# Fox sample paging: per-batch bias spreading moved to the GpSimd DMA queue, and the order of two sync-queue load stages exchanged

A Trainium2 kernel in raw Bass, reviewed for correctness before it was run.

## The reference

~~~python
import jax, jax.numpy as jnp
from jax import lax
import numpy as np
D_MODEL = 1024
BATCH = 1
SEQ = 1024
DEPTH = 1
DEC_BATCH = 8
DEC_SEQ = 8
PAST_LEN = 2048
PAGE_SIZE = 128
HEAD_DIM = 64
N_FOX_HEADS = 8
DIL_PATTERNS = ((128, 1), (512, 4), (2048, 16))
DIL_HEADS_PER_GROUP = 4
N_DIL_HEADS = DIL_HEADS_PER_GROUP * len(DIL_PATTERNS)
W_FOX = N_FOX_HEADS * HEAD_DIM
W_DIL = N_DIL_HEADS * HEAD_DIM
W_DIL_OUT = DIL_HEADS_PER_GROUP * HEAD_DIM
IN_SIZES = (W_FOX, W_FOX, W_FOX, N_FOX_HEADS, W_DIL, W_DIL, W_DIL, D_MODEL, D_MODEL)
D_IN = sum(IN_SIZES)
N_MEM = 256
N_XHEADS = 4
XHEAD_DIM = D_MODEL // N_XHEADS
D_FF = 2816
CONV_W = 3
ROPE_THETA = 10000.0
RMS_EPS = 1e-6
Q_BLOCK = 128
FGATE_BIAS_MEAN = 3.0
kernel_name = 'fox_dilated_gated_hybrid_step'
def rmsnorm(x, g):
    x32 = x.astype(jnp.float32)
    y = x32 * lax.rsqrt(jnp.mean(x32 * x32, axis=-1, keepdims=True) + RMS_EPS)
    return y.astype(x.dtype) * g
def split_heads(t, n_heads):
    return t.reshape(t.shape[0], t.shape[1], n_heads, HEAD_DIM)
def rope(x, pos):
    half = HEAD_DIM // 2
    inv_freq = ROPE_THETA ** (-jnp.arange(half, dtype=jnp.float32) / half)
    ang = pos.astype(jnp.float32)[:, None] * inv_freq[None, :]
    cos = jnp.cos(ang)[:, None, :]
    sin = jnp.sin(ang)[:, None, :]
    x32 = x.astype(jnp.float32)
    x1, x2 = x32[..., :half], x32[..., half:]
    return jnp.concatenate([x1 * cos - x2 * sin, x2 * cos + x1 * sin], axis=-1).astype(x.dtype)
def mixer_inputs(xn, pos, w_in, b_fgate):
    z = xn @ w_in
    cuts = []
    acc = 0
    for n in IN_SIZES[:-1]:
        acc += n
        cuts.append(acc)
    fq, fk, fv, fz, dq, dk, dv, gate_fox, gate_dil = jnp.split(z, cuts, axis=-1)
    logf = jax.nn.log_sigmoid(fz.astype(jnp.float32) + b_fgate.astype(jnp.float32))
    dq = rope(split_heads(dq, N_DIL_HEADS), pos)
    dk = rope(split_heads(dk, N_DIL_HEADS), pos)
    return (split_heads(fq, N_FOX_HEADS), split_heads(fk, N_FOX_HEADS), split_heads(fv, N_FOX_HEADS),
            logf, dq, dk, split_heads(dv, N_DIL_HEADS), gate_fox, gate_dil)
def fox_prompt(q, k, v, logf):
    B, S, H, dh = q.shape
    nb = S // Q_BLOCK
    c = jnp.cumsum(logf, axis=1)
    c_keys = c.transpose(0, 2, 1)
    kpos = jnp.arange(S)
    q_blocks = q.reshape(B, nb, Q_BLOCK, H, dh).transpose(1, 0, 2, 3, 4)
    c_blocks = c.reshape(B, nb, Q_BLOCK, H).transpose(1, 0, 3, 2)
    def block(args):
        qb, cb, bi = args
        s = jnp.einsum('bqhd,bkhd->bhqk', qb, k).astype(jnp.float32) * (dh ** -0.5)
        s = s + cb[..., None] - c_keys[:, :, None, :]
        qpos = bi * Q_BLOCK + jnp.arange(Q_BLOCK)
        s = jnp.where(kpos[None, None, None, :] <= qpos[None, None, :, None], s, -jnp.inf)
        p = jax.nn.softmax(s, axis=-1)
        return jnp.einsum('bhqk,bkhd->bqhd', p.astype(v.dtype), v)
    o = lax.map(block, (q_blocks, c_blocks, jnp.arange(nb)))
    return o.transpose(1, 0, 2, 3, 4).reshape(B, S, H, dh)
def fox_sample(q, k_new, v_new, logf_new, kv_past, logf_past):
    P = kv_past.shape[1]
    T = q.shape[1]
    dh = q.shape[-1]
    k_all = jnp.concatenate([kv_past[:, :, 0], k_new.astype(kv_past.dtype)], axis=1)
    v_all = jnp.concatenate([kv_past[:, :, 1], v_new.astype(kv_past.dtype)], axis=1)
    c = jnp.cumsum(jnp.concatenate([logf_past.astype(jnp.float32), logf_new], axis=1), axis=1)
    c_q = c[:, P:]
    s = jnp.einsum('bqhd,bkhd->bhqk', q, k_all).astype(jnp.float32) * (dh ** -0.5)
    s = s + c_q.transpose(0, 2, 1)[..., None] - c.transpose(0, 2, 1)[:, :, None, :]
    mask = jnp.arange(P + T)[None, :] <= (P + jnp.arange(T))[:, None]
    s = jnp.where(mask[None, None], s, -jnp.inf)
    p = jax.nn.softmax(s, axis=-1)
    return jnp.einsum('bhqk,bkhd->bqhd', p.astype(v_all.dtype), v_all)
def band_attn(q, k, v, n_back):
    N, L, H, dh = q.shape
    blk = n_back
    nb = -(-L // blk)
    pad = nb * blk - L
    qb = jnp.pad(q, ((0, 0), (0, pad), (0, 0), (0, 0))).reshape(N, nb, blk, H, dh)
    kp = jnp.pad(k, ((0, 0), (blk, pad), (0, 0), (0, 0))).reshape(N, nb + 1, blk, H, dh)
    vp = jnp.pad(v, ((0, 0), (blk, pad), (0, 0), (0, 0))).reshape(N, nb + 1, blk, H, dh)
    kw = jnp.concatenate([kp[:, :-1], kp[:, 1:]], axis=2)
    vw = jnp.concatenate([vp[:, :-1], vp[:, 1:]], axis=2)
    s = jnp.einsum('ncqhd,nckhd->nchqk', qb, kw).astype(jnp.float32) * (dh ** -0.5)
    qi = jnp.arange(blk)[:, None]
    kj = jnp.arange(2 * blk)[None, :]
    dist = blk + qi - kj
    key_sub = (jnp.arange(nb)[:, None, None] - 1) * blk + kj[None]
    valid = (dist >= 0) & (dist <= n_back) & (key_sub >= 0)
    s = jnp.where(valid[None, :, None], s, -jnp.inf)
    lse = jax.nn.logsumexp(s, axis=-1)
    p = jnp.exp(s - lse[..., None])
    o = jnp.einsum('nchqk,nckhd->ncqhd', p.astype(vw.dtype), vw).reshape(N, nb * blk, H, dh)[:, :L]
    lse = lse.transpose(0, 1, 3, 2).reshape(N, nb * blk, H)[:, :L]
    return o, lse
def dil_group_prompt(q, k, v, window, dilation):
    B, S, H, dh = q.shape
    L = S // dilation
    def to_sub(t):
        return t.reshape(B, L, dilation, H, dh).transpose(0, 2, 1, 3, 4).reshape(B * dilation, L, H, dh)
    o, lse = band_attn(to_sub(q), to_sub(k), to_sub(v), window // dilation)
    o = o.reshape(B, dilation, L, H, dh).transpose(0, 2, 1, 3, 4).reshape(B, S, H, dh)
    lse = lse.reshape(B, dilation, L, H).transpose(0, 2, 1, 3).reshape(B, S, H)
    return o, lse
def dil_group_sample(q, k_new, v_new, buf_kv, window, dilation):
    Lb = buf_kv.shape[1]
    T = q.shape[1]
    dh = q.shape[-1]
    k_all = jnp.concatenate([buf_kv[:, :, 0], k_new.astype(buf_kv.dtype)], axis=1)
    v_all = jnp.concatenate([buf_kv[:, :, 1], v_new.astype(buf_kv.dtype)], axis=1)
    n_steps = window // dilation
    idx = Lb + jnp.arange(T)[:, None] - dilation * jnp.arange(n_steps + 1)[None, :]
    valid = idx >= 0
    idx = jnp.maximum(idx, 0)
    kg = k_all[:, idx]
    vg = v_all[:, idx]
    s = jnp.einsum('bthd,btjhd->bhtj', q, kg).astype(jnp.float32) * (dh ** -0.5)
    s = jnp.where(valid[None, None], s, -jnp.inf)
    lse = jax.nn.logsumexp(s, axis=-1)
    p = jnp.exp(s - lse[..., None])
    o = jnp.einsum('bhtj,btjhd->bthd', p.astype(vg.dtype), vg)
    new_buf = jnp.stack([k_all[:, T:], v_all[:, T:]], axis=2)
    return o, lse.transpose(0, 2, 1), new_buf
def mix_by_denominator(outs, lses):
    w = jax.nn.softmax(jnp.stack(lses, axis=0), axis=0)
    o = jnp.sum(w[..., None] * jnp.stack(outs, axis=0).astype(jnp.float32), axis=0)
    return o.astype(outs[0].dtype)
def mixer_merge(o_fox, o_dil, gate_fox, gate_dil, w_br_fox, w_br_dil, w_mix_out):
    B, S = o_fox.shape[0], o_fox.shape[1]
    y_fox = o_fox.reshape(B, S, W_FOX) @ w_br_fox
    y_dil = o_dil.reshape(B, S, W_DIL_OUT) @ w_br_dil
    merged = jax.nn.sigmoid(gate_fox) * y_fox + jax.nn.sigmoid(gate_dil) * y_dil
    return merged @ w_mix_out
def memory_kv(mem, g_mem, w_xkv):
    B, M = mem.shape[0], mem.shape[1]
    return (rmsnorm(mem, g_mem) @ w_xkv).reshape(B, M, 2, N_XHEADS, XHEAD_DIM)
def cross_attn(xn, mem_kv, w_xq, w_xo):
    B, S, _ = xn.shape
    q = (xn @ w_xq).reshape(B, S, N_XHEADS, XHEAD_DIM)
    s = jnp.einsum('bqhd,bkhd->bhqk', q, mem_kv[:, :, 0].astype(q.dtype)).astype(jnp.float32) * (XHEAD_DIM ** -0.5)
    p = jax.nn.softmax(s, axis=-1)
    o = jnp.einsum('bhqk,bkhd->bqhd', p.astype(q.dtype), mem_kv[:, :, 1].astype(q.dtype))
    return o.reshape(B, S, D_MODEL) @ w_xo
def conv_ffn(xn, conv_buf, w_up, w_conv, b_conv, w_down):
    S = xn.shape[1]
    u = xn @ w_up
    up = jnp.concatenate([conv_buf.astype(u.dtype), u], axis=1)
    h = b_conv + sum(w_conv[i] * up[:, i:i + S] for i in range(CONV_W))
    gate, val = jnp.split(h, 2, axis=-1)
    out = (jax.nn.gelu(gate) * val) @ w_down
    return out, up[:, S:]
def setup_inputs(seed: int = 0) -> dict:
    key = jax.random.key(seed)
    ks = jax.random.split(key, 32)
    f32 = jnp.float32
    def nrm(k, shape, scale=1.0):
        return scale * jax.random.normal(k, shape, f32)
    n_pages = PAST_LEN // PAGE_SIZE
    n_used = DEC_BATCH * n_pages
    n_pool = n_used + max(1, n_used // 4)
    page_table = jax.random.permutation(ks[5], n_pool)[:n_used].reshape(DEC_BATCH, n_pages).astype(jnp.int32)
    win_shape = lambda w: (DEPTH, DEC_BATCH, min(w, PAST_LEN), 2, DIL_HEADS_PER_GROUP, HEAD_DIM)
    return {
        'x_prompt': nrm(ks[0], (BATCH, SEQ, D_MODEL)),
        'x_sample': nrm(ks[1], (DEC_BATCH, DEC_SEQ, D_MODEL)),
        'mem_prompt': nrm(ks[2], (BATCH, N_MEM, D_MODEL)),
        'cache_fox_kv': nrm(ks[3], (n_pool, DEPTH, PAGE_SIZE, 2, N_FOX_HEADS, HEAD_DIM)),
        'cache_fox_logf': jax.nn.log_sigmoid(FGATE_BIAS_MEAN + nrm(ks[4], (n_pool, DEPTH, PAGE_SIZE, N_FOX_HEADS))),
        'page_table': page_table,
        'cache_win128_kv': nrm(ks[6], win_shape(DIL_PATTERNS[0][0])),
        'cache_win512_kv': nrm(ks[7], win_shape(DIL_PATTERNS[1][0])),
        'cache_win2048_kv': nrm(ks[8], win_shape(DIL_PATTERNS[2][0])),
        'cache_mem_kv': nrm(ks[9], (DEPTH, DEC_BATCH, N_MEM, 2, N_XHEADS, XHEAD_DIM)),
        'cache_ffn_conv': nrm(ks[10], (DEPTH, DEC_BATCH, CONV_W - 1, 2 * D_FF)),
        'g_mix': 1.0 + nrm(ks[11], (DEPTH, D_MODEL), 0.02),
        'w_in': nrm(ks[12], (DEPTH, D_MODEL, D_IN), D_MODEL ** -0.5),
        'b_fgate': FGATE_BIAS_MEAN + nrm(ks[13], (DEPTH, N_FOX_HEADS), 0.5),
        'w_br_fox': nrm(ks[14], (DEPTH, W_FOX, D_MODEL), W_FOX ** -0.5),
        'w_br_dil': nrm(ks[15], (DEPTH, W_DIL_OUT, D_MODEL), W_DIL_OUT ** -0.5),
        'w_mix_out': nrm(ks[16], (DEPTH, D_MODEL, D_MODEL), D_MODEL ** -0.5),
        'g_xattn': 1.0 + nrm(ks[17], (DEPTH, D_MODEL), 0.02),
        'g_mem': 1.0 + nrm(ks[18], (DEPTH, D_MODEL), 0.02),
        'w_xq': nrm(ks[19], (DEPTH, D_MODEL, D_MODEL), D_MODEL ** -0.5),
        'w_xkv': nrm(ks[20], (DEPTH, D_MODEL, 2 * D_MODEL), D_MODEL ** -0.5),
        'w_xo': nrm(ks[21], (DEPTH, D_MODEL, D_MODEL), D_MODEL ** -0.5),
        'g_ffn': 1.0 + nrm(ks[22], (DEPTH, D_MODEL), 0.02),
        'w_up': nrm(ks[23], (DEPTH, D_MODEL, 2 * D_FF), D_MODEL ** -0.5),
        'w_conv': nrm(ks[24], (DEPTH, CONV_W, 2 * D_FF), CONV_W ** -0.5),
        'b_conv': nrm(ks[25], (DEPTH, 2 * D_FF), 0.02),
        'w_down': nrm(ks[26], (DEPTH, D_FF, D_MODEL), D_FF ** -0.5),
        'g_final': 1.0 + nrm(ks[27], (D_MODEL,), 0.02),
    }
def reference(x_prompt, x_sample, mem_prompt, cache_fox_kv, cache_fox_logf, page_table,
              cache_win128_kv, cache_win512_kv, cache_win2048_kv, cache_mem_kv, cache_ffn_conv,
              g_mix, w_in, b_fgate, w_br_fox, w_br_dil, w_mix_out,
              g_xattn, g_mem, w_xq, w_xkv, w_xo,
              g_ffn, w_up, w_conv, b_conv, w_down, g_final):
    B, S, _ = x_prompt.shape
    Bd, T, _ = x_sample.shape
    P = page_table.shape[1] * PAGE_SIZE
    pos_p = jnp.arange(S)
    pos_s = P + jnp.arange(T)
    win_caches = (cache_win128_kv, cache_win512_kv, cache_win2048_kv)
    fox_kv_p, fox_lf_p, fox_kv_s, fox_lf_s = [], [], [], []
    win_p = [[] for _ in DIL_PATTERNS]
    win_s = [[] for _ in DIL_PATTERNS]
    mem_p, conv_p, conv_s = [], [], []
    xp = x_prompt
    xs = x_sample
    for l in range(DEPTH):
        xn = rmsnorm(xp, g_mix[l])
        fq, fk, fv, flf, dq, dk, dv, gf, gd = mixer_inputs(xn, pos_p, w_in[l], b_fgate[l])
        o_fox = fox_prompt(fq, fk, fv, flf)
        outs, lses = [], []
        for g, (win, dil) in enumerate(DIL_PATTERNS):
            hs = slice(g * DIL_HEADS_PER_GROUP, (g + 1) * DIL_HEADS_PER_GROUP)
            o, lse = dil_group_prompt(dq[:, :, hs], dk[:, :, hs], dv[:, :, hs], win, dil)
            outs.append(o)
            lses.append(lse)
            lw = min(win, S)
            win_p[g].append(jnp.stack([dk[:, S - lw:, hs], dv[:, S - lw:, hs]], axis=2))
        o_dil = mix_by_denominator(outs, lses)
        xp = xp + mixer_merge(o_fox, o_dil, gf, gd, w_br_fox[l], w_br_dil[l], w_mix_out[l])
        fox_kv_p.append(jnp.stack([fk, fv], axis=2))
        fox_lf_p.append(flf)
        mkv = memory_kv(mem_prompt, g_mem[l], w_xkv[l])
        xp = xp + cross_attn(rmsnorm(xp, g_xattn[l]), mkv, w_xq[l], w_xo[l])
        mem_p.append(mkv)
        ff, cb = conv_ffn(rmsnorm(xp, g_ffn[l]), jnp.zeros((B, CONV_W - 1, 2 * D_FF), xp.dtype),
                          w_up[l], w_conv[l], b_conv[l], w_down[l])
        xp = xp + ff
        conv_p.append(cb)
        xn = rmsnorm(xs, g_mix[l])
        fq, fk, fv, flf, dq, dk, dv, gf, gd = mixer_inputs(xn, pos_s, w_in[l], b_fgate[l])
        kv_past = cache_fox_kv[page_table, l].reshape(Bd, P, 2, N_FOX_HEADS, HEAD_DIM)
        lf_past = cache_fox_logf[page_table, l].reshape(Bd, P, N_FOX_HEADS)
        o_fox = fox_sample(fq, fk, fv, flf, kv_past, lf_past)
        outs, lses = [], []
        for g, (win, dil) in enumerate(DIL_PATTERNS):
            hs = slice(g * DIL_HEADS_PER_GROUP, (g + 1) * DIL_HEADS_PER_GROUP)
            o, lse, nbuf = dil_group_sample(dq[:, :, hs], dk[:, :, hs], dv[:, :, hs], win_caches[g][l], win, dil)
            outs.append(o)
            lses.append(lse)
            win_s[g].append(nbuf)
        o_dil = mix_by_denominator(outs, lses)
        xs = xs + mixer_merge(o_fox, o_dil, gf, gd, w_br_fox[l], w_br_dil[l], w_mix_out[l])
        fox_kv_s.append(jnp.stack([fk, fv], axis=2))
        fox_lf_s.append(flf)
        xs = xs + cross_attn(rmsnorm(xs, g_xattn[l]), cache_mem_kv[l], w_xq[l], w_xo[l])
        ff, cb = conv_ffn(rmsnorm(xs, g_ffn[l]), cache_ffn_conv[l], w_up[l], w_conv[l], b_conv[l], w_down[l])
        xs = xs + ff
        conv_s.append(cb)
    y_prompt = rmsnorm(xp, g_final)
    y_sample = rmsnorm(xs, g_final)
    new_fox_kv_prompt = jnp.stack(fox_kv_p)
    new_fox_logf_prompt = jnp.stack(fox_lf_p)
    new_fox_kv_sample = jnp.stack(fox_kv_s)
    new_fox_logf_sample = jnp.stack(fox_lf_s)
    new_win128_prompt = jnp.stack(win_p[0])
    new_win512_prompt = jnp.stack(win_p[1])
    new_win2048_prompt = jnp.stack(win_p[2])
    new_win128_sample = jnp.stack(win_s[0])
    new_win512_sample = jnp.stack(win_s[1])
    new_win2048_sample = jnp.stack(win_s[2])
    new_mem_kv_prompt = jnp.stack(mem_p)
    new_ffn_conv_prompt = jnp.stack(conv_p)
    new_ffn_conv_sample = jnp.stack(conv_s)
    return (y_prompt, y_sample,
            new_fox_kv_prompt, new_fox_logf_prompt, new_fox_kv_sample, new_fox_logf_sample,
            new_win128_prompt, new_win512_prompt, new_win2048_prompt,
            new_win128_sample, new_win512_sample, new_win2048_sample,
            new_mem_kv_prompt, new_ffn_conv_prompt, new_ffn_conv_sample)
_drawn_inputs = setup_inputs
def setup_inputs(seed=0):
    import zlib
    import numpy as np
    out = dict(_drawn_inputs(seed))
    spreads = {}
    factors = {'g_mix': 2.816,
     'g_xattn': 8.0,
     'g_mem': 2.888,
     'g_ffn': 2.803,
     'b_conv': 3.601,
     'g_final': 3.086}
    for name, (base, spread) in spreads.items():
        noise = np.random.default_rng([zlib.crc32(name.encode()), seed]).standard_normal(out[name].shape)
        drawn = base * np.exp(spread * noise) if base else spread * noise
        out[name] = __import__('jax').numpy.asarray(drawn.astype(out[name].dtype))
    for name, factor in factors.items():
        out[name] = (out[name] * factor).astype(out[name].dtype)
    return out
~~~

## The kernel before

This version passed the check below.

Parts that the change does not touch are left out, as marked.

~~~python
from contextlib import ExitStack
import numpy as np
import concourse.bass as bass
from concourse import mybir
F32 = mybir.dt.float32
I32 = mybir.dt.int32
ALU = mybir.AluOpType
ACT = mybir.ActivationFunctionType
AX = mybir.AxisListType.X
P = 128
D = 1024
KD = D // P
S = 1024
NQ = S // P
NB, NS = 8, 8
SM = NB * NS
TOK = S + SM
TT = NQ + 1
PAST, PAGE = 2048, 128
NPG = PAST // PAGE
N_POOL = 160
DH = 64
HF, HD = 8, 4
WINS = ((128, 1), (512, 4), (2048, 16))
NG = len(WINS)
O_FQ, O_FK, O_FV, O_FZ, O_DQ = 0, 512, 1024, 1536, 1544
O_DK, O_DV, O_GF, O_GD = O_DQ + 768, O_DQ + 1536, O_DQ + 2304, O_DQ + 2304 + D
NMEM, HX, DX = 256, 4, 256
FF = 2816
NF = FF // P
QSCALE = DH ** -0.5
XSCALE = DX ** -0.5
EPS = 1e-6
NEG = -1e30
CHUNKS = ((0, 512), (512, 288), (800, 288))
CUT = CHUNKS[2][0]
# ... lines 37 to 74 left out
CONST_COLS = [("ident", 128), ("ones", 128), ("upto", 128), ("after", 128), ("band_mask", 256),
# ... lines 76 to 108 left out
DWID = 3 * P + NG * NS
SBUF_COLS = 53000
def build(nc, I, O, TAB):
    with ExitStack() as ctx:
        arena = ctx.enter_context(nc.sbuf_tensor("arena", [P, SBUF_COLS], F32))
        ptab = ctx.enter_context(nc.sbuf_tensor("ptab", [1, NB * NPG], I32))
        psum = ctx.enter_context(nc.psum_tensor("psum", [P, 4096], F32))
# ... lines 116 to 122 left out
        def sem(name):
            return ctx.enter_context(nc.semaphore(name))
# ... lines 125 to 143 left out
        G_NAMES = ("g_mix", "g_xattn", "g_mem", "g_ffn")
# ... lines 145 to 179 left out
        TAB_ALL = 16 * (1 + TT)
# ... lines 181 to 227 left out
        def norm_dve(dve, n):
            s, z, c0, T, g = n["s"], n["z"], n["col0"], n["tiles"], n["g"]
            def keep(i):
                t, r = T[i]
                dve.wait_ge(s["turned"], z["turned"] + i + 1)
                for h in range(2):
                    bank = banks[2 * (i % 2) + h]
                    last = dve.tensor_tensor(n["dst"][:, 4 * h:4 * h + 4, t * P:t * P + r],
                                             bank[:, 0:4 * r].rearrange("p (k t) -> p k t", k=4),
                                             g[:, 4 * h:4 * h + 4].unsqueeze(2).to_broadcast([P, 4, r]), ALU.mult)
                last.then_inc(s["kept"], 1)
            for i, (t, r) in enumerate(T):
                dve.wait_ge(s["rooted"], z["rooted"] + i + 1)
# ... lines 241 to 251 left out
        def norm_pe(pe, n):
            s, z = n["s"], n["z"]
            for i, (t, r) in enumerate(n["tiles"]):
                pe.wait_ge(s["scaled"], z["scaled"] + i + 1)
                if i >= 2:
                    pe.wait_ge(s["kept"], z["kept"] + i - 1)
                for k in range(KD):
                    last = pe.transpose(banks[2 * (i % 2) + k // 4][:, (k % 4) * r:(k % 4 + 1) * r],
# ... lines 260 to 286 left out
        NU = 2 * TT
        def foxproj_sp(sp):
            sp.dma_start(wfz, w_in[:, :, O_FZ:O_FZ + HF]).then_inc(fp["wfz_in"], 16)
            sp.dma_start(wA, w_in[:, :, O_FV:O_FV + 512]).then_inc(fp["wv_in"], 16)
            sp.dma_start(wB, w_in[:, :, O_FK:O_FK + 512]).then_inc(fp["wk_in"], 16)
        def foxproj2_sp(sp):
            sp.wait_ge(fp["computed"], TT)
            sp.dma_start(wA, w_in[:, :, O_FQ:O_FQ + 512]).then_inc(fp["wv_in"], 16)
        def foxproj_pe(pe):
            pe.wait_ge(*nth(n1, "kept", TT))
            pe.wait_ge(fp["wfz_in"], 16)
            for x, (c0, cw) in enumerate(CHUNKS):
# ... lines 299 to 407 left out
        FOXOUT = 16 * (2 + TT)
# ... lines 409 to 428 left out
        SHIFTS = NB * NG
# ... lines 430 to 435 left out
        SCORES = [psum[:, 2048:3072], psum[:, 3072:4096]]
        def attention(items, Pb, PTs, NM, L, lag):
# ... lines 438 to 440 left out
            for step, here in enumerate(steps):
# ... lines 442 to 452 left out
                i = step - lag - 2
                if 0 <= i < len(items) and items[i].get("after") is not None:
                    here.append(dict(kind="o", i=i, n=n_groups))
                    o_turn[i] = n_groups + 1
# ... lines 457 to 466 left out
        def att_pe(pe, a):
            s, z, items = a["s"], a["z"], a["items"]
            for step, here in enumerate(a["steps"]):
                if step < len(items):
# ... lines 471 to 475 left out
                    for c0 in range(0, it["W"], 512):
                        c1 = min(c0 + 512, it["W"])
                        masked = m0 < c1
                        for x, (q, k) in enumerate(it["qk"]):
                            last = pe.matmul(st[:, c0:c1], q, k[:, c0:c1], start=(x == 0),
                                             stop=(x == len(it["qk"]) - 1 and not masked))
                        if masked:
                            lo = max(m0, c0)
# ... lines 484 to 521 left out
        def att_act(act, a):
            s, z, items = a["s"], a["z"], a["items"]
            for step, here in enumerate(a["steps"]):
                if step < len(items):
# ... lines 526 to 528 left out
                    W = items[step]["W"]
# ... lines 530 to 535 left out
        def att_dve(dve, a):
            s, z, items = a["s"], a["z"], a["items"]
            inv = normed = 0
            for step, here in enumerate(a["steps"]):
                if step < len(items):
                    dve.wait_ge(s["scored"], z["scored"] + step + 1)
                    dve.tensor_reduce(a["NM"][:, step:step + 1], SCORES[step % 2][:, 0:items[step]["W"]], AX,
                                      ALU.max, negate=True).then_inc(s["maxed"], 1)
                if 1 <= step <= len(items) and items[step - 1]["p_normed"]:
                    i = step - 1
                    dve.wait_ge(s["expd"], z["expd"] + i + 1)
# ... lines 547 to 589 left out
        for u in range(NQ):
            for h in range(HF):
                o, pair, o_wait = o_of(u * HF + h)
                fox_items.append(dict(
                    W=(u + 1) * P, qk=[(QTh[0:66, h, u * P:(u + 1) * P], KTh[0:66, h, :])],
# ... lines 595 to 638 left out
        for g in range(NG):
            totals = dict(vstored=16 * n_vstores(g), **{
                f"stored{x}": 16 * (stored_before(g, NQ + x) + (NB if x == NQ % 2 else 0)) for x in range(2)})
            s, z = again("dil", "computed rope_a rope_b rope_c roped v_copied turned kept stored0 "
                         "stored1 vstored", lambda n: totals.get(n, TT))
            for n in ("w_in", "rope_in"):
# ... lines 645 to 684 left out
        def dil_turn(pe, g, t):
            s, z, r = dp[g]["s"], dp[g]["z"], rows_of(t)
            pe.wait_ge(s["roped"], z["roped"] + t + 1)
            if t >= 2:
                pe.wait_ge(s["kept"], z["kept"] + t - 1)
            for j in range(4 if t < NQ else 2):
                last = pe.transpose(banks[4 + t % 2][:, j * P:j * P + r], rot[t % 2][0:r, j * P:(j + 1) * P],
# ... lines 692 to 725 left out
        def dilproj_act(act, g):
# ... lines 727 to 730 left out
            for t in range(TT + 1):
# ... lines 732 to 740 left out
                if u < NQ:
                    v = bank.rearrange("p (j t) -> p j t", j=4)
                    act.activation(QTd[:, :, u * P:(u + 1) * P], v[:, 0:2, :], ACT.Copy, scale=QSCALE)
                    act.activation(KTd[:, :, u * P:(u + 1) * P], v[:, 2:4, :], ACT.Copy).then_inc(s["kept"], 1)
                else:
                    for j in range(2):
                        for a in range(2):
                            last = act.activation(
                                qbD[64 * a:64 * a + 64, g, j, :, 8 * a:8 * a + 8],
                                bank[64 * a:64 * a + 64, j * P:j * P + SM].rearrange("p (b c) -> p b c", c=NS),
                                ACT.Copy, scale=QSCALE)
                    last.then_inc(s["kept"], 1)
        def dil_pool(pool, g):
            s, z, w = dp[g]["s"], dp[g]["z"], WINS[g][0]
# ... lines 755 to 768 left out
        for g in range(NG):
            items = []
            for u in range(NQ):
# ... lines 772 to 777 left out
                for hh in range(HD):
# ... lines 779 to 782 left out
                    items.append(dict(
                        W=nb * P, qk=[(QTd[64 * a:64 * a + 64, j, u * P:(u + 1) * P],
# ... lines 785 to 790 left out
        def dilatt_pe(pe, g):
            pe.wait_ge(*nth(dp[g], "kept", TT))
            pe.wait_ge(*nth(dp[g], "v_copied", TT))
            att_pe(pe, att_dil[g])
# ... lines 795 to 872 left out
        def paged(turns, groups, R, kts, s_sb, p_blocks, p_keep, pv, v_parts, o_ps, o_sb, o_blocks, stats, take_out, tail_at,
# ... lines 874 to 877 left out
            NM, L, GM = stats[:, 0:NB], stats[:, NB:2 * NB], stats[:, 2 * NB:].rearrange("p (b x) -> p b x", b=NB)
# ... lines 879 to 881 left out
            totals = dict(turned=NB * nt, kept_even=(NB * nt + 1) // 2, kept_odd=NB * nt // 2, scored=NB * len(gl),
                          drained=NB * nd, p_turned=NB * nps, p_kept=NB * nps, made=NB * made)
            s, z = again("pages", "turned kept_even kept_odd scored drained maxed expd p_turned p_kept inverted "
                         "mixed scaled o_turned taken made", lambda n: totals.get(n, NB))
            sched, tails, scores = [], [], []
            tail = [("P", q) for q in range(nps)] + [("V", q) for q in range(v_parts)] + [("O", 0)]
            for b in range(NB):
                for i in range(nt):
                    sched.append(("T", b, i))
                    more = bool(scores)
                    while more:
                        sched.append(scores.pop(0))
                        if sched[-1][0] == "M":
                            tails += [(k, sched[-1][1], q) for k, q in tail]
                        more = bool(scores) and (scores[0][0] == "M" or gl[scores[0][2]]["turned"] is None)
                    if tails and (i >= tail_at or tails[0][0] != "P"):
                        sched.append(tails.pop(0))
                    scores += [("S", b, x) for x in range(len(gl))
                               if gl[x]["turned"] == i + 1 or (i == 0 and gl[x]["turned"] is None)]
                scores.append(("M", b, 0))
            sched += scores + tails + [(k, NB - 1, q) for k, q in tail]
            scored_by = []
            for b in range(NB):
                order = [x for k, bb, x in sched if k == "S" and bb == b]
                for n, x in enumerate(order):
                    if gl[x]["turned"] is not None:
# ... lines 908 to 914 left out
        def pages_pe(pe, a, k_ready, v_ready):
            s, z, R = a["s"], a["z"], a["R"]
            n_d = 0
            for what, b, i in a["sched"]:
# ... lines 919 to 926 left out
                elif what == "S":
# ... lines 928 to 934 left out
                    if g["first"]:
                        if n_d >= 2:
                            pe.wait_ge(s["drained"], z["drained"] + n_d - 1)
                        if a["made"]:
                            pe.wait_ge(s["made"], z["made"] + b + 1)
# ... lines 940 to 976 left out
        def turn_keep(eng, a, b, i, copy):
# ... lines 978 to 980 left out
            G = b * a["nkt"] + next(x for x, t in enumerate(sorted(need)) if t > i)
# ... lines 982 to 985 left out
        def pages_act(act, a):
            s, z, R = a["s"], a["z"], a["R"]
            for what, b, i in a["sched"]:
                if what == "T" and (b * a["nt"] + i) % 2 == 0:
                    turn_keep(act, a, b, i, lambda o, x: act.activation(o, x, ACT.Copy))
                elif what == "M":
# ... lines 992 to 996 left out
        def pages_dve(dve, a, make=None):
            s, z, R = a["s"], a["z"], a["R"]
            n_d = 0
            for what, b, i in a["sched"]:
                x = a["s_sb"][b % 2][0:R, :]
                if what == "T" and i == 0 and a["made"]:
                    make(dve, b)
                if what == "T" and (b * a["nt"] + i) % 2 == 1:
                    turn_keep(dve, a, b, i, dve.tensor_copy)
                elif what == "S" and a["groups"](b, None)[i]["drain"] is not None:
                    at, width, add = a["groups"](b, None)[i]["drain"]
                    dve.wait_ge(s["scored"], z["scored"] + a["scored_at"][(b, i)])
# ... lines 1009 to 1011 left out
                    if add is None:
                        dve.tensor_copy(x[:, at:at + width], bank)
                        dve.tensor_reduce(a["GM"][0:R, b, k:k + 1], bank, AX, ALU.max).then_inc(s["drained"], 1)
                    else:
                        if a["add_ready"] is not None:
                            a["add_ready"](dve, b, i)
                        dve.tensor_tensor_reduce(x[:, at:at + width], bank, add, 1.0, NEG, ALU.add, ALU.max,
                                                 a["GM"][0:R, b, k:k + 1]).then_inc(s["drained"], 1)
                    n_d += 1
                elif what == "M":
                    dve.wait_ge(s["drained"], z["drained"] + (b + 1) * a["nd"])
                    dve.tensor_reduce(a["NM"][0:R, b:b + 1], a["GM"][0:R, b, :], AX, ALU.max, negate=True).then_inc(s["maxed"], 1)
                elif what == "P":
# ... lines 1025 to 1033 left out
                    last.then_inc(s["p_kept"], 1)
                elif what == "V" and i == a["v_parts"] - 1:
                    dve.wait_ge(s["inverted"], z["inverted"] + b + 1)
                    dve.wait_ge(s["mixed"], z["mixed"] + b + 1)
# ... lines 1038 to 1059 left out
        SF = PAST + P
# ... lines 1061 to 1071 left out
        biasN = take(SM, f0 + 33144)
        kn_f = take(512, f0 + 33208)
        lfs = take(NPG * SM, f0 + 22016).rearrange("p (n c) -> p n c", n=NPG)
        lf_all = take(NPG * SM, f0 + 33760).rearrange("p (n c) -> p n c", n=NPG)
        s_ptab = sem("page_table_loaded")
        s_lf = sem("past_log_forgets_loaded")
        fb = sems("foxbias", "suffix cleared summed kept new_kept new_in new_turned new_spread")
        s_bias = [sem(f"fox_bias_rows_spread{g}") for g in range(4)]
        fk_in = [sem(f"fox_k_page_in{i}") for i in range(3)]
        fv_in = [sem(f"fox_v_pages_in{i}") for i in range(2)]
        kv_pool = I["cache_fox_kv"].rearrange("n l s v h d -> n (l s) v (h d)")
        lf_pool = I["cache_fox_logf"].rearrange("n l s h -> n (l s) h")
        def lf_sp(sp):
            sp.dma_start(ptab[:, :], I["page_table"].rearrange("b n -> (b n)").unsqueeze(0)).then_inc(s_ptab, 16)
            sp.wait_ge(s_ptab, 16)
            for n in range(NB * NPG):
                pid = sp.value_load(ptab[0:1, n:n + 1], min_val=0, max_val=N_POOL - 1)
                b, p = n // NPG, n % NPG
                sp.dma_start(lf_all[:, p, b * HF:(b + 1) * HF],
                             lf_pool[bass.ds(pid, 1), :, :].rearrange("o s h -> (o s) h")).then_inc(s_lf, 16)
        def spread_bias(sp, b, G):
            for j in range(4):
                rows = biasT[b * HF + 2 * j:b * HF + 2 * j + 2, 512 * G:512 * (G + 1)]
                sp.dma_start(bias_f[32 * j:32 * j + 16, G, :],
                             rows.unsqueeze(1).to_broadcast([2, NS, 512])).then_inc(s_bias[G], 16)
        def foxpages_sp(sp):
            sp.wait_ge(cb["second"], 4)
            sp.wait_ge(*nth(dp[NG - 1], "vstored", 16 * n_vstores(NG - 1)))
            for x in range(2):
                sp.wait_ge(*nth(dp[NG - 1], f"stored{x}", 16 * (stored_before(NG - 1, NQ + x) + (NB if x == NQ % 2 else 0))))
            sp.wait_ge(s_foxout, FOXOUT)
            sp.wait_ge(fp["kstored0"], 16 * 5)
            sp.wait_ge(fp["kstored1"], 16 * 4)
            sp.dma_start(kn_f[0:SM, :], kv_new_s[:, 0, :]).then_inc(fb["new_in"], 16)
            sp.dma_start(tab_f, TAB["fox_sample"]).then_inc(fb["new_in"], 16)
            sp.dma_start(vn_f[0:SM, :], kv_new_s[:, 1, :]).then_inc(fb["new_in"], 16)
            for m in range(NB * NPG):
                b, p = m // NPG, m % NPG
                if m >= 3:
                    sp.wait_ge(*nth(pg_fox, "turned", m - 2))
                rows = pool_rows(sp, m)
                sp.dma_start(k_fox[:, m % 3, :], rows[:, 0, :]).then_inc(fk_in[m % 3], 16)
                if b >= 2 and p == 0:
                    sp.wait_ge(*nth(pg_fox, "mixed", b - 1))
                sp.dma_start(v_fox[:, b % 2, p, :], rows[:, 1, :]).then_inc(fv_in[b % 2], 16)
                if m == 2:
                    sp.wait_ge(fb["kept"], 3)
                    for G in range(4):
                        spread_bias(sp, 0, G)
                if m >= 10 and (m - 10) % 4 == 0:
                    bb, G = (m - 10) // 16 + 1, (m - 10) // 4 % 4
                    if bb < NB:
                        sp.wait_ge(*nth(pg_fox, "drained", (bb - 1) * 5 + 2 + G))
                        spread_bias(sp, bb, G)
        def pool_rows(sp, m):
            pid = sp.value_load(ptab[0:1, m:m + 1], min_val=0, max_val=N_POOL - 1)
            return kv_pool[bass.ds(pid, 1), :, :, :].rearrange("o s v c -> (o s) v c")
        def fox_turns(b):
            return [dict(blocks=[k_fox[:, (b * NPG + p) % 3, j * P:(j + 1) * P] for j in range(4)],
                         dst=lambda kt, p=p: kt[:, :, (p % 4) * P:(p % 4 + 1) * P],
                         src=lambda bank: bank.rearrange("p (j c) -> p j c", j=4)) for p in range(NPG)]
        def fox_groups(b, kt):
            out = []
            for G in range(NPG // 4):
                mms = [] if kt is None else [(32 * j, 0, 512, qbF[:, j, b, :], kt[:, j, :], True, True) for j in range(4)]
                out.append(dict(turned=4 * (G + 1), first=True, mms=mms, drain=(G * 512, 512, bias_f[:, G, :])))
            out.append(dict(turned=None, first=True, drain=(PAST, SM, newadd[:, b, :]),
                            mms=[(32 * j, 0, SM, qbF[:, j, b, :], ktn_f[:, j, :], True, True) for j in range(4)]))
            return out
        def fox_pv(b):
            for p in range(NPG + 1):
                v = v_fox[:, b % 2, p, :] if p < NPG else vn_f
                yield [(banks[6][32 * j:32 * j + 16, 0:P], PT_f[:, p, j, :], v[:, j * P:(j + 1) * P], p == 0, p == NPG)
                       for j in range(4)]
        def fox_p_keep(i, bank):
            n = min(4, NPG + 1 - 4 * i)
            v = bank[:, 0:n * P].rearrange("p (n j c) -> p n j c", j=4, c=32)
            yield PT_f[:, 4 * i:4 * i + n, :, :], v[:, :, :, 0:16], None
        def fox_add_ready(eng, b, i):
            if i < 4:
                eng.wait_ge(s_bias[i], 64 * (b + 1))
        pg_fox = count_scores(paged(fox_turns, fox_groups, P, kts_f, s_fox, NPG + 1, fox_p_keep, fox_pv, 4, banks[6][:, 0:P],
                                    o_fox, 1, stats_f, pair_out(oTf, 4), 4, add_ready=fox_add_ready))
        def foxpages_pe(pe):
            pe.wait_ge(cb["second"], 4)
            pe.wait_ge(s_lf, 16 * NB * NPG)
            pe.wait_ge(fb["suffix"], NPG)
            for p in range(NPG):
                out = psum[0:SM, p * P:(p + 1) * P]
                pe.matmul(out, lf_all[:, p, :], cst["after"], start=True, stop=False)
                last = pe.matmul(out, lfs[:, p, :], ones, start=False, stop=True)
            pe.matmul(banks[4][0:HF, 0:SM], lfn[0:SM, NQ, :], cst["new_sum"][0:SM, :], start=True,
                      stop=True).then_inc(fb["summed"], 1)
            pe.wait_ge(fb["new_in"], 48)
            for j in range(4):
                last = pe.transpose(banks[5][:, j * SM:(j + 1) * SM], kn_f[0:SM, j * P:(j + 1) * P], ident[0:SM, 0:SM])
            last.then_inc(fb["new_turned"], 1)
            pe.wait_ge(fb["new_kept"], 1)
            pe.matmul(banks[7][:, 0:SM], pick_head, biasN[0:HF, :], start=True, stop=True).then_inc(fb["new_spread"], 1)
            pe.wait_ge(fb["kept"], 3)
            pages_pe(pe, pg_fox, lambda e, b, i: e.wait_ge(fk_in[(b * NPG + i) % 3], 16 * ((b * NPG + i) // 3 + 1)),
                     lambda e, b: e.wait_ge(fv_in[b % 2], 16 * NPG * (b // 2 + 1)))
        def foxpages_act(act):
            act.wait_ge(fb["summed"], 1)
            act.activation(biasT[0:SM, 1024:2048], psum[0:SM, 1024:2048], ACT.Copy).then_inc(fb["kept"], 1)
            pages_act(act, pg_fox)
        def foxpages_dve(dve):
            dve.wait_ge(s_lf, 16 * NB * NPG)
            dve.memset(lfs[:, NPG - 1, :], 0.0).then_inc(fb["suffix"], 1)
            for n, p in enumerate(range(NPG - 2, -1, -1)):
                dve.wait_ge(fb["suffix"], n + 1)
                dve.tensor_tensor(lfs[:, p, :], lfs[:, p + 1, :], lf_all[:, p + 1, :], ALU.add).then_inc(fb["suffix"], 1)
            dve.memset(bias_f, 0.0)
            dve.memset(vn_f[SM:P, :], 0.0)
            dve.wait_ge(fb["summed"], 1)
            dve.tensor_copy(biasN[0:HF, :], banks[4][0:HF, 0:SM]).then_inc(fb["new_kept"], 1)
            dve.tensor_copy(biasT[0:SM, 0:1024], psum[0:SM, 0:1024]).then_inc(fb["kept"], 1)
            for i in range(2):
                dve.memset(s_fox[i][:, PAST + SM:], 0.0)
            dve.wait_ge(fb["new_turned"], 1)
            dve.tensor_copy(ktn_f, banks[5][:, 0:4 * SM].rearrange("p (j c) -> p j c", j=4)).then_inc(fb["kept"], 1)
            dve.wait_ge(fb["new_in"], 48)
            dve.wait_ge(fb["new_spread"], 1)
            dve.tensor_tensor(newadd, newadd, banks[7][:, 0:SM].unsqueeze(1).to_broadcast([P, NB, SM]),
                              ALU.add).then_inc(fb["cleared"], 1)
            dve.wait_ge(fb["cleared"], 1)
            pages_dve(dve, pg_fox)
        DPG, RD = 13, 64
        kv_dil = take(2 * DPG * 512, f0).rearrange("p (b n v c) -> p b n v c", b=2, n=DPG, v=2)
# ... lines 1201 to 1213 left out
        dv_in = [sem(f"window_v_pages_in{i}") for i in range(2)]
        dn2 = sems("winnew", "in cleared turned kept")
        W0 = (0, 1, 5, 13)
        def dilpages_sp(sp):
            for b in range(NB):
                if b < 2:
                    sp.wait_ge(*nth(pg_fox, "mixed", NB - 1 + b))
                for v in range(2):
                    if b >= 2:
# ... lines 1223 to 1227 left out
                if b == 0:
                    pages_over(sp, pg_fox)
                    sp.dma_start(tab_d, TAB["win_sample"]).then_inc(dn2["in"], 16)
                    sp.wait_ge(dn2["cleared"], 1)
                    for g, (w, _) in enumerate(WINS):
                        new = O[f"win{w}_s"][0, :, w - NS:w].rearrange("b s v h d -> b s v (h d)")
                        for bb in range(NB):
                            sp.dma_start(kn_d[bb * NS:(bb + 1) * NS, g, :], new[bb, :, 0, :]).then_inc(dn2["in"], 16)
                        sp.dma_start(vn_d[g * NS:(g + 1) * NS, :, :],
                                     new[:, :, 1, :].rearrange("b s c -> s b c")).then_inc(dn2["in"], 16)
        DN_IN = 16 * (1 + NG * (NB + 1))
# ... lines 1239 to 1247 left out
        def dil_groups(b, kt):
            out = []
            for x, (g, p0, n, turned) in enumerate(((0, 0, 1, 1), (1, 1, 4, 3), (2, 5, 4, 5), (2, 9, 4, 7))):
                mms = []
                for k in range(n) if kt is not None else ():
                    for j in range(2):
                        q = qbD[:, 0, j, b, :] if g == 0 else qz[b % 2][:, j, p0 - 1 + k, :]
                        mms.append((32 * j, g * P, (g + 1) * P, q, kt[:, j, k * P:(k + 1) * P], g == 0, x == 3 and k == n - 1))
                out.append(dict(turned=turned, first=g == 0, mms=mms, drain=(0, DWID, win_mask) if x == 3 else None))
            out.append(dict(turned=None, first=False, drain=None,
# ... lines 1258 to 1284 left out
        def dilpages_pe(pe):
            pages_over(pe, pg_fox)
            pe.wait_ge(dn2["in"], DN_IN)
            for g in range(NG):
# ... lines 1289 to 1291 left out
            last.then_inc(dn2["turned"], 1)
            pe.wait_ge(dn2["kept"], 1)
            pages_pe(pe, pg_dil, lambda e, b, i: e.wait_ge(dk_in[b % 2], 16 * NG * (b // 2 + 1)),
                     lambda e, b: e.wait_ge(dv_in[b % 2], 16 * NG * (b // 2 + 1)))
        def dilpages_act(act):
            pages_over(act, pg_fox)
            pages_act(act, pg_dil)
        def dilpages_dve(dve):
            pages_over(dve, pg_fox)
            for i in range(2):
                dve.memset(s_dil[i][0:RD, DWID:512], 0.0)
            dve.memset(vn_d, 0.0).then_inc(dn2["cleared"], 1)
            dve.wait_ge(dn2["in"], DN_IN)
            dve.wait_ge(dn2["turned"], 1)
            dve.tensor_copy(ktn_d.rearrange("p g j c -> p (g j c)"), banks[5][:, 0:NG * 2 * SM]).then_inc(dn2["kept"], 1)
            pages_dve(dve, pg_dil, dil_make)
        merged = take(KD * TOK, f0).rearrange("p (k t) -> p k t", k=KD)
# ... lines 1309 to 1319 left out
        def gates_sp(sp):
            for q in range(4):
                if q == 0:
                    pages_over(sp, pg_fox)
                elif q == 1:
                    pages_over(sp, pg_dil)
# ... lines 1326 to 1332 left out
        GU = [(m, c0, cw) for m in range(KD) for c0, cw in CHUNKS]
# ... lines 1334 to 1422 left out
        nm_ = norm("normmem", [(0, P), (1, P)], lambda i: take(D, xc + 512 + (3 + i) * D), "g_mem", memT, 2 * TT,
                   lambda i: take(D, xc + 512 + D * (i % 2)), take(D, xc + 512 + 2 * D),
                   load=lambda t: I["mem_prompt"][0, t * P:(t + 1) * P, :], ring=2)
        cx = sems("cross", "computed copied turned kept w_in0 w_in1 kvstored")
        w_xkv = I["w_xkv"][0].rearrange("(k p) n -> p k n", p=P)
        w_xq = I["w_xq"][0].rearrange("(k p) n -> p k n", p=P)
        w_xo = I["w_xo"][0].rearrange("(k p) n -> p k n", p=P)
        XW = [(w_xkv, n) for n in range(4)] + [(w_xq, n) for n in range(2)] + [(w_xo, n) for n in range(2)]
        XU_END = [2, 4, 6, 8, 20, 32]
# ... lines 1432 to 1442 left out
        def cross_pe(pe):
            norm_pe(pe, n2)
            pe.wait_ge(*nth(n2, "kept", TT))
            norm_pe(pe, nm_)
            pe.wait_ge(*nth(nm_, "kept", 2))
            for u in range(8):
                n, t = u // 2, u % 2
# ... lines 1450 to 1457 left out
            for v in range(4):
                t, h = v // 2, v % 2
                pe.wait_ge(cx["copied"], 4)
                if v >= 2:
                    pe.wait_ge(cx["kept"], v - 1)
                for j in range(4):
                    last = pe.transpose(banks[6 + v % 2][:, j * P:(j + 1) * P],
# ... lines 1465 to 1491 left out
        def cross_dve(dve):
# ... lines 1493 to 1495 left out
            for v in range(4):
                t, h = v // 2, v % 2
                dve.wait_ge(cx["turned"], v + 1)
                dve.tensor_copy(KTm[:, 4 * h:4 * h + 4, t * P:(t + 1) * P],
                                banks[6 + v % 2].rearrange("p (j t) -> p j t", j=4)).then_inc(cx["kept"], 1)
        def cross_pool(pool):
            pool.wait_ge(cx["copied"], 8)
# ... lines 1503 to 1508 left out
        for u in range(NQ):
            for h in range(HX):
# ... lines 1511 to 1515 left out
                cross_items.append(dict(
                    W=NMEM, qk=[(QTc[:, 2 * h + x, u * P:(u + 1) * P], KTm[:, 2 * h + x, :]) for x in range(2)],
# ... lines 1518 to 1520 left out
        def crossatt(eng, run):
            eng.wait_ge(cx["copied"], 32)
            eng.wait_ge(cx["computed"], 32)
            eng.wait_ge(cx["kept"], 4)
            run(eng, att_x)
        v_x = take(2 * 2 * D, B2).rearrange("p (b t c) -> p b t c", b=2, t=2)
# ... lines 1527 to 1589 left out
        UW = 2 + S + NB * (2 + NS)
# ... lines 1591 to 1615 left out
        def mlp_pe(pe):
            norm_pe(pe, n3)
            pe.wait_ge(*nth(n3, "kept", TT))
            pe.wait_ge(s_old, 16)
            for q in range(2):
# ... lines 1621 to 1637 left out
        def mlp_act(act):
            norm_act(act, n3)
            act.wait_ge(*nth(n3, "scaled", TT))
            act.wait_ge(*nth(n3, "kept", TT))
            act.wait_ge(mp["old_kept"], 1)
            for u in range(NU2 + 1):
                if u < NU2:
# ... lines 1645 to 1659 left out
                    act.activation(t2[u % 2][:, CUT:TOK], tail, ACT.Identity, bias=conv_wb[:, 3, f:f + 1],
                                   scale=conv_wb[:, 2, f:f + 1]).then_inc(mp["biased"], 1)
                if u >= 1 and (u - 1) % 2 == 0:
                    v = u - 1
                    act.wait_ge(mp["tap2"], 2 * (v + 1))
# ... lines 1665 to 1697 left out
        cvo = [take(11 * P, B2 - KD * TOK + 5632 + 11 * P * i) for i in range(2)]
        cv = sems("convout", "turned kept stored0 stored1")
        def convout_pe(pe, q):
            if q == 0:
# ... lines 1702 to 1704 left out
            else:
                pe.wait_ge(cv["kept"], q)
            for f in range(11):
                last = pe.transpose(psum[0:18, 2048 + f * P:2048 + (f + 1) * P], last_u[:, 11 * q + f, :], ident)
            last.then_inc(cv["turned"], 1)
        def convout_act(act):
            act.wait_ge(mp["computed"], NU2)
            for q in range(4):
                act.wait_ge(cv["turned"], q + 1)
                if q >= 2:
                    act.wait_ge(cv[f"stored{q % 2}"], 32)
                act.activation(cvo[q % 2][0:18, :], psum[0:18, 2048:2048 + 11 * P], ACT.Copy).then_inc(cv["kept"], 1)
        def convout_pool(pool):
            for q in range(4):
                pool.wait_ge(cv["kept"], q + 1)
                c = 11 * P * q
                pool.dma_start(O["conv_p"][0, 0, :, c:c + 11 * P], cvo[q % 2][0:2, :]).then_inc(cv[f"stored{q % 2}"], 16)
# ... lines 1722 to 1758 left out
        LC = 3 * TT + 2
# ... lines 1760 to 1767 left out
                act.activation(std[0:r, LC + t:LC + t + 1], ssq[0:r, LC + t:LC + t + 1], ACT.Sqrt,
                               bias=eps_t[0:r, :], scale=1.0 / D).then_inc(ln["s"]["rooted"], 1)
        def down_dve(dve):
            dve.wait_ge(dn_["g_in"], 16)
            for u in range(4 * TT):
                q, t = u // TT, u % TT
                r = rows_of(t)
                dve.wait_ge(dn_["computed"], u + 1)
                xr = x_res[0:r, t, 256 * q:256 * q + 256]
                dve.tensor_tensor(xr, xr, banks[u % 2][0:r, 0:256], ALU.add).then_inc(dn_["added"], 1)
                if q == 3 and t >= 1:
                    last_norm(dve, t - 1)
            last_norm(dve, NQ)
        def last_norm(dve, t):
            r = rows_of(t)
            dve.wait_ge(*nth(ln, "rooted", t + 1))
            dve.reciprocal(rstd[0:r, LC + t:LC + t + 1], std[0:r, LC + t:LC + t + 1]).then_inc(ln["s"]["inverted"], 1)
            dve.wait_ge(*nth(ln, "inverted", t + 1))
            dve.scalar_tensor_tensor(out=x_res[0:r, t, :], in0=x_res[0:r, t, :], scalar=rstd[0:r, LC + t:LC + t + 1],
                                     in1=gfin[0:r, :], op0=ALU.mult, op1=ALU.mult).then_inc(s_out, 1)
        def down_pool(pool):
            for t in range(TT):
                pool.wait_ge(s_out, t + 1)
                dst = O["y_p"][0, t * P:(t + 1) * P, :] if t < NQ else O["y_s"].rearrange("b s d -> (b s) d")
                pool.dma_start(dst, x_res[0:rows_of(t), t, :]).then_inc(s_y, 16)
            pool.wait_ge(s_y, 16 * TT)
            pool.wait_ge(s_shift, 16 * SHIFTS)
            pool.wait_ge(s_foxout, FOXOUT)
            pool.wait_ge(fp["kstored0"], 16 * 5)
            pool.wait_ge(fp["kstored1"], 16 * 4)
            for g in range(NG):
                pool.wait_ge(*nth(dp[g], "vstored", 16 * n_vstores(g)))
                for x in range(2):
                    n = stored_before(g, NQ + x) + (NB if x == NQ % 2 else 0)
                    if n:
                        pool.wait_ge(*nth(dp[g], f"stored{x}", 16 * n))
            pool.wait_ge(cx["kvstored"], 32)
            pool.wait_ge(cv["stored0"], 64)
            pool.wait_ge(cv["stored1"], 64)
        block = ctx.enter_context(nc.Block())
        @block.sync
        def _(sp):
            prep_sp(sp)
            norm_sp(sp, n1)
            foxproj_sp(sp)
            lf_sp(sp)
            foxproj2_sp(sp)
            for g in range(NG):
                dilproj_sp(sp, g)
            foxpages_sp(sp)
            dilpages_sp(sp)
            gates_sp(sp)
            mix_sp(sp)
            cross_sp(sp)
            xpages_sp(sp)
            mlp_sp(sp)
            down_sp(sp)
        @block.gpsimd
        def _(pool):
            prep_pool(pool)
            foxproj_pool(pool)
            shift_pool(pool)
            for g in range(NG):
                dil_pool(pool, g)
            cross_pool(pool)
            convout_pool(pool)
            down_pool(pool)
        @block.scalar
        def _(act):
            prep_act(act)
            act.wait_ge(s_clear, 3)
            norm_act(act, n1)
            foxproj_act(act)
            foxatt_act(act)
            for g in range(NG):
                dilproj_act(act, g)
                dilatt_other(act, g, att_act)
            combine_act(act)
            act.wait_ge(cb["second"], 4)
            foxpages_act(act)
            dilpages_act(act)
            gates_act(act)
            cross_act(act)
            crossatt(act, att_act)
            xpages_act(act)
            mlp_act(act)
            convout_act(act)
            down_act(act)
        @block.vector
        def _(dve):
            prep_dve(dve)
            norm_dve(dve, n1)
            foxproj_dve(dve)
            foxatt_dve(dve)
            for g in range(NG):
                dilproj_dve(dve, g)
                dilatt_other(dve, g, att_dve)
            combine_dve(dve)
            foxpages_dve(dve)
            dilpages_dve(dve)
            gates_dve(dve)
            mix_dve(dve)
            cross_dve(dve)
            crossatt(dve, att_dve)
            xpages_dve(dve)
            crossout_dve(dve)
            mlp_dve(dve)
            down_dve(dve)
        @block.tensor
        def _(pe):
# ... lines 1878 to 1897 left out
IN_NAMES = ["x_prompt", "x_sample", "mem_prompt", "cache_fox_kv", "cache_fox_logf", "page_table",
# ... lines 1899 to 1901 left out
OUTS = [("y_p", (1, S, D)), ("y_s", (NB, NS, D)),
# ... lines 1903 to 1909 left out
def kernel(**inputs):
# ... lines 1911 to 1914 left out
    for name in IN_NAMES:
        a = np.ascontiguousarray(inputs[name])
        arrays[f"in_{name}"] = a
        ins[name] = nc.dram_tensor(f"in_{name}", a.shape, mybir.dt.from_np(a.dtype), kind="ExternalInput").ap()
# ... lines 1919 to 1921 left out
    for name, a in c.items():
        arrays[f"tab_{name}"] = np.ascontiguousarray(a)
        tabs[name] = nc.dram_tensor(f"tab_{name}", a.shape, F32, kind="ExternalInput").ap()
    for name, shape in OUTS:
        outs[name] = nc.dram_tensor(f"out_{name}", shape, F32, kind="ExternalOutput").ap()
# ... lines 1927 to 1930 left out
~~~

## The change

The sync queue carries all K and V page loads of the paged fox attention and also had to stop for the copies that spread each batch's forget-gate bias rows over the score partitions. The change moves those copies into a new `foxpages_pool` on the GpSimd queue. There each 512-column slice of `bias_f` is refilled for the next batch as the vector engine's drain count advances, so page loads no longer queue behind bias waits. The sync queue also loads the fox Q weights (`foxproj2_sp`) before the 128 small past-log-forget loads (`lf_sp`), so that the projection is not delayed by them.

~~~diff
--- before.py
+++ after.py
@@ -1113,17 +1113,15 @@
                 sp.dma_start(k_fox[:, m % 3, :], rows[:, 0, :]).then_inc(fk_in[m % 3], 16)
                 if b >= 2 and p == 0:
                     sp.wait_ge(*nth(pg_fox, "mixed", b - 1))
                 sp.dma_start(v_fox[:, b % 2, p, :], rows[:, 1, :]).then_inc(fv_in[b % 2], 16)
-                if m == 2:
-                    sp.wait_ge(fb["kept"], 3)
-                    for G in range(4):
-                        spread_bias(sp, 0, G)
-                if m >= 10 and (m - 10) % 4 == 0:
-                    bb, G = (m - 10) // 16 + 1, (m - 10) // 4 % 4
-                    if bb < NB:
-                        sp.wait_ge(*nth(pg_fox, "drained", (bb - 1) * 5 + 2 + G))
-                        spread_bias(sp, bb, G)
+        def foxpages_pool(pool):
+            pool.wait_ge(fb["kept"], 3)
+            for b in range(NB):
+                for G in range(4):
+                    if b:
+                        pool.wait_ge(*nth(pg_fox, "drained", (b - 1) * 5 + 1 + G))
+                    spread_bias(pool, b, G)
         def pool_rows(sp, m):
             pid = sp.value_load(ptab[0:1, m:m + 1], min_val=0, max_val=N_POOL - 1)
             return kv_pool[bass.ds(pid, 1), :, :, :].rearrange("o s v c -> (o s) v c")
         def fox_turns(b):
@@ -1809,10 +1807,10 @@
         def _(sp):
             prep_sp(sp)
             norm_sp(sp, n1)
             foxproj_sp(sp)
+            foxproj2_sp(sp)
             lf_sp(sp)
-            foxproj2_sp(sp)
             for g in range(NG):
                 dilproj_sp(sp, g)
             foxpages_sp(sp)
             dilpages_sp(sp)
@@ -1828,8 +1826,9 @@
             foxproj_pool(pool)
             shift_pool(pool)
             for g in range(NG):
                 dil_pool(pool, g)
+            foxpages_pool(pool)
             cross_pool(pool)
             convout_pool(pool)
             down_pool(pool)
         @block.scalar
~~~

## The check

The check is the build for the chip, then a run in the instruction-level simulator with its race detector on. The run must end, and the outputs must be finite and agree with the reference within bounds. The ways it can end:

A. it passes
B. a data race: two accesses to the same memory (SBUF, PSUM or DRAM) that nothing orders, a PSUM bank conflict among them
C. a semaphore race: a wait that different increments can meet, or an increment or clear that is not ordered with a wait and can change what the wait sees
D. deadlock or hang: instructions wait on each other for ever, whether the build finds the cycle, the simulator stops, or the run times out
E. NaN or inf turns up in an output or on the way
F. wrong values: finite, but they differ from the reference by more than the check allows
G. a read of memory that was never written or still holds another tile's data, or an access out of bounds
H. the build refuses the kernel: no space, an operand or instruction that the hardware rules do not allow, or a check of the builder such as low-precision accumulation
I. the chip stops the program with an error

## The review, before the run

**Refill of `bias_f` (highest risk).** `bias_f[:, G, :]` is a single buffer per G. It is written by `spread_bias` and read by the vector engine as `add` in `dve.tensor_tensor_reduce(x[:, at:at + width], bank, add, ...)`. The only guard on a refill is now `pool.wait_ge(*nth(pg_fox, "drained", (b - 1) * 5 + 1 + G))`. The old guard was `(bb - 1) * 5 + 2 + G`, so the drain order decides which count is right.

`fox_groups` appends the four page groups first and the new-token group last, as x = 4 with `turned=None`. The schedule does not keep that order. `paged` queues `("S", b, x)` when `gl[x]["turned"] == i + 1 or (i == 0 and gl[x]["turned"] is None)`.

- After `T(b,0)` it queues S(b,4), which is popped after `T(b,1)`.
- S(b,0) is queued at i = 3 and popped after `T(b,4)`.
- S(b,1) and S(b,2) follow after `T(b,8)` and `T(b,12)`.
- S(b,3) is popped after `T(b+1,0)`.

The drain order in each batch is therefore 4, 0, 1, 2, 3. The drain of page group G in batch b−1 brings the count to 5(b−1) + 1 + (G+1) = 5(b−1) + 2 + G. The new wait stops one short.

For b = 1, G = 0, the GpSimd queue waits for `drained` ≥ 1. That is only the new-token drain, which reads `newadd` and not `bias_f`. It may then overwrite `bias_f[..., 0, :]` while S(0,0) has yet to read batch 0's rows. For G = 1 it waits for S(0,0) while S(0,1) is the reader, and so on for every G and b ≥ 1.

**Search for another edge.** The GpSimd queue no longer has the page loop's `turned` waits around these copies. `foxpages_pool` never waits on `s_bias`. The vector engine's `eng.wait_ge(s_bias[i], 64 * (b + 1))` orders its read after a fill, not before the next one. Nothing orders the read before the refill, so this is a write-after-read race.

The same gap leaves the batch 1 copies to slice 0 unordered with the batch 0 copies to the same bytes. The Trainium skill (DMA: Bandwidth & Descriptors) says that two DMAs on one queue are not ordered in their writes.

**`s_bias[G]` counts.** Each spread adds 4 × 16 = 64, so the totals match. With the early refill, though, eight copies can be in flight on `s_bias[0]`, and a wait for 64 can be met by a mixture of both batches. This is a second fault with the same cause. A copy touches the data before its completion increment, so the data race should be reported first. If it were not reported, finite wrong biases could result.

**Checked and found safe.**
- First fill: `pool.wait_ge(fb["kept"], 3)` covers both `biasT` halves and the `ktn_f` copy; the `bias_f` memset precedes the vector engine's `kept` increments.
- Deadlock: the new wait is weaker than the old one, and `foxpages_pool` comes after all `dil_pool` stores and before `cross_pool`, whose inputs come later.
- `lf_sp` after `foxproj2_sp`: `fp["computed"]` needs only the projection inputs. `lf_all` and `ptab` are used later, behind `s_lf` and in sync program order.
- `lf_all` has to survive until the paging stage anyway, so loading it later opens no new overlap.
- Operands: fp32 to fp32 with no cast; a zero-step broadcast source is allowed, and the destination of 16 partitions by 512 matches 2 × 8 × 512.
- End of stage: the vector engine waits for all of `s_bias` up to 512, so no copy outlives the paging.
- Numerics and uninitialised reads: unchanged.

The least trusted place is the `+ 1 + G` in `foxpages_pool`.

A 3%, B 76%, C 13%, D 1%, E 1%, F 4%, G 1%, H 1%, I 0%.

Forecast: B.

## The result

The version failed with a data race.

~~~text
RaceCondition: Single-core race (core 0)
WRITE(arena) without proper synchronization with prior op WRITE(arena) that updates fox_bias_rows_spread0 to 16, but this WRITE only waited on fox_bias_rows_spread0 >= 0. Both are SDMA packets (numbered per (queue, engine) ring, over the whole run, in the order their producers registered them): prior is packets on SWDGE queue 0 (qPoolDynamic) engines 0,1 (#134 on engine 0); current is packets on SWDGE queue 0 (qPoolDynamic) engines 0,1 (#150 on engine 0): same ring (engine 0), but no packet from #134 up to (not including) #150 carries DMB or WB, and a bit on the later packet itself orders noth [cut]
Prior Instruction I-4961 :  PL DMACopy wait:S[foxbias_kept]>=3 out=[dt.float32@arena_set+44584:[[53000, 16], [1, 1], [1, 512]]] in=[dt.float32@arena_set+46632:[[53000, 2], [0, 8], [1, 512]]] queue=qPoolDynamic mode=Copy oob_is_err=True cce_op=AluOpType.bypass single_packet=False ant_dge_precooked=False  update:S[fox_bias_rows_spread0]+=16
Current Instruction I-4978 :  PL DMACopy wait:S[pages_drained]>=1 out=[dt.float32@arena_set+44584:[[53000, 16], [1, 1], [1, 512]]] in=[dt.float32@arena_set+470632:[[53000, 2], [0, 8], [1, 512]]] queue=qPoolDynamic mode=Copy oob_is_err=True cce_op=AluOpType.bypass single_packet=False ant_dge_precooked=False  update:S[fox_bias_rows_spread0]+=16
~~~

## The repair

A later version passed the same check. Against the failing version:

~~~diff
--- before.py
+++ after.py
@@ -1113,19 +1113,20 @@
                 sp.dma_start(k_fox[:, m % 3, :], rows[:, 0, :]).then_inc(fk_in[m % 3], 16)
                 if b >= 2 and p == 0:
                     sp.wait_ge(*nth(pg_fox, "mixed", b - 1))
                 sp.dma_start(v_fox[:, b % 2, p, :], rows[:, 1, :]).then_inc(fv_in[b % 2], 16)
         def foxpages_pool(pool):
             pool.wait_ge(fb["kept"], 3)
             for b in range(NB):
                 for G in range(4):
                     if b:
-                        pool.wait_ge(*nth(pg_fox, "drained", (b - 1) * 5 + 1 + G))
+                        pool.wait_ge(*nth(pg_fox, "drained", (b - 1) * 5 + 2 + G))
+                        pool.wait_ge(s_bias[G], 64 * b)
                     spread_bias(pool, b, G)
         def pool_rows(sp, m):
             pid = sp.value_load(ptab[0:1, m:m + 1], min_val=0, max_val=N_POOL - 1)
             return kv_pool[bass.ds(pid, 1), :, :, :].rearrange("o s v c -> (o s) v c")
         def fox_turns(b):
             return [dict(blocks=[k_fox[:, (b * NPG + p) % 3, j * P:(j + 1) * P] for j in range(4)],
                          dst=lambda kt, p=p: kt[:, :, (p % 4) * P:(p % 4 + 1) * P],
                          src=lambda bank: bank.rearrange("p (j c) -> p j c", j=4)) for p in range(NPG)]
         def fox_groups(b, kt):
~~~

## Why

**The fault.** In `foxpages_pool` the wait before a refill of `bias_f[:, G, :]` is one drain short:

`pool.wait_ge(*nth(pg_fox, "drained", (b - 1) * 5 + 1 + G))`

**Which copies collide.** The arena row is 53000 columns (`SBUF_COLS`). Both instructions write 16 partitions by 512 columns at offset 44584.
- The prior copy, I-4961, reads at 46632, which is partition 0. It waits for `foxbias_kept` ≥ 3 and increments `fox_bias_rows_spread0`. That is b = 0, G = 0, j = 0.
- The current copy, I-4978, reads at 470632 = 8 × 53000 + 46632, which is partition 8 = 1 × `HF`. It waits for `pages_drained` ≥ 1 = (1 − 1) × 5 + 1 + 0. That is b = 1, G = 0, j = 0.

So batch 1's first copy overwrites the slice that batch 0's first copy fills.

**Why nothing orders them.** `paged` queues the new-token group (x = 4, `turned=None`) at i = 0 and pops it after `T(b,1)`. Page group 0 is queued at i = 3 and popped after `T(b,4)`. Groups 1, 2 and 3 follow. Each batch drains in the order 4, 0, 1, 2, 3.

Drain count 1 is therefore S(0,4). `fox_add_ready` waits on `s_bias` only under `if i < 4`, so this drain proves nothing about any fill. The GpSimd queue itself waits on no `s_bias`. The tool says the same: "this WRITE only waited on fox_bias_rows_spread0 >= 0". Sharing a ring does not help, since the tool finds no barrier bit on the packets between the two.

By the same arithmetic the count 5(b−1) + 1 + G never covers the drain that reads slice G of batch b−1. That drain brings the count to 5(b−1) + 2 + G. So the refill is also unordered with the vector engine's read of the old rows. The run stopped at the write-write pair, so it does not show this second race; the code does.

**The version before** waited for `(bb - 1) * 5 + 2 + G` and had no explicit `s_bias` wait before a refill. It passed because S(bb−1, G) drains only after the vector engine has waited for `s_bias[G]` ≥ 64·bb. The right drain count carries both orderings: the fill has landed, and it has been read.

**The repair.**
- `(b - 1) * 5 + 2 + G` restores the missing drain. It removes the write-after-read race, and through the vector engine's own wait it also removes the write-write race.
- `pool.wait_ge(s_bias[G], 64 * b)` states the write-write ordering directly on the queue that issues the copies. Eight trips of 64 per G make 64·b exactly the total of the earlier fills, so the wait cannot hang.

Together they are a cure and not a silencing. By the code, the second line is implied by the first. Alone it would remove the reported message and leave the read of the old rows unprotected (not run).

The move to the GpSimd queue and the exchange of `foxproj2_sp` and `lf_sp` stay in the passing version, so neither causes the race by itself.

**Not settled.** No run has only one of the two repair lines. Whether the checker would accept the corrected count alone from the GpSimd queue is therefore not shown; from the sync queue it did. The two instruction numbers differ by 17 where 16 copies are counted; the `wait_ge` that the code issues between them would account for the odd one, though the message does not list it, and the trips rest on the offsets and the wait value.

## On a chip

Yes: the Trainium skill's page "DMA: Bandwidth & Descriptors" says that a later DMA on the same engine and queue may find an earlier one's write unfinished, so the two fills can land in either order. By the code, batch b's rows can also replace batch b−1's before the vector engine has added them, which would give finite wrong attention scores with no error; how often was not run.

## The review in hindsight

The review was right in letter and in cause. The deciding step was to replay the scheduling in `paged` and not to trust the order in which `fox_groups` appends. That gave "The drain order in each batch is therefore 4, 0, 1, 2, 3" and the count 5(b−1) + 2 + G, one more than the new wait.

It led with the write-after-read on `bias_f`, while the tool reported the write-write pair. The review did name that pair: "The same gap leaves the batch 1 copies to slice 0 unordered with the batch 0 copies to the same bytes." It confined this to batch 1 and slice 0. The wait is one short for every G and every b ≥ 1, so the same holds for the other slices and batches. This is a narrow statement and not a wrong one.

Its safe list covered the exchanged sync stages and the deadlock question. The passing version keeps both the exchange and the new queue, which bears that out.

## What to carry to other kernels

When a refill of a single buffer is guarded by a progress count, list the events in the order in which the schedule emits them, and check that the awaited count includes the very event that reads the old contents. An event that comes before that read in the count, and neither touches the buffer nor waits for its fill, does not show that the buffer is free. Such a wait can carry two orderings at once, the read of the old data and the landing of the earlier fill, so being one short can lose both. Being issued on the same DMA queue does not by itself order two copies that write the same bytes.
